# A change to a kernel

A Trainium2 kernel in Tile. Each change is traced through the code before it is run; then its result is given, and at the end why.

## The inputs

From the reference program:

~~~python
D_MODEL = 1024
BATCH = 1
SEQ = 512
DEPTH = 1
HEAD_DIM = 64
POOL_WINDOWS = (2, 4, 8, 16)
POOL_WIDTH = D_MODEL // 4
POOL_GROUP = POOL_WIDTH // len(POOL_WINDOWS)
RWKV_WIDTH = 3 * D_MODEL // 8
RWKV_HEADS = RWKV_WIDTH // HEAD_DIM
DECAY_LORA = 64
ICLR_LORA = 64
GATE_LORA = 128
VRES_LORA = 32
RWKV_GN_EPS = 64e-5
RWKV_COLS = 3 * RWKV_WIDTH + DECAY_LORA + ICLR_LORA + GATE_LORA
MLSTM_WIDTH = D_MODEL - POOL_WIDTH - RWKV_WIDTH
MLSTM_HEADS = MLSTM_WIDTH // HEAD_DIM
MLSTM_CONV = 4
MLSTM_CHUNK = 64
MLSTM_COLS = 4 * MLSTM_WIDTH + 2 * MLSTM_HEADS
D_MIX = POOL_WIDTH + RWKV_WIDTH + MLSTM_WIDTH
D_IN = POOL_WIDTH + RWKV_COLS + MLSTM_COLS
N_EXPERTS = 32
TOP_K = 4
D_FF = D_MODEL
SWIGLU_LIMIT = 7.0
SWIGLU_ALPHA = 1.702
MOE_BLOCK = 256
LN_EPS = 1e-5
DEEPNORM_ALPHA = (2 * DEPTH) ** 0.25
DEEPNORM_BETA = (8 * DEPTH) ** -0.25
kernel_name = 'hybrid_pool_rwkv7_mlstm_moe_deepnorm'
F32 = jnp.float32
~~~

The reference program's inputs, by name, type and shape:

~~~text
x: float32 [1, 512, 1024]
w_in: float32 [1, 1024, 3212]
pool_w: float32 [1, 4, 64, 64]
pool_scale: float32 [1, 256]
rwkv_mu: float32 [1, 1408]
rwkv_w0: float32 [1, 384]
rwkv_w2: float32 [1, 64, 384]
rwkv_a0: float32 [1, 384]
rwkv_a2: float32 [1, 64, 384]
rwkv_g2: float32 [1, 128, 384]
rwkv_kk_scale: float32 [1, 384]
rwkv_ka: float32 [1, 384]
rwkv_rk: float32 [1, 6, 64]
rwkv_lnx_g: float32 [1, 384]
rwkv_lnx_b: float32 [1, 384]
rwkv_v0: float32 [0, 384]
rwkv_v1: float32 [0, 1024, 32]
rwkv_v2: float32 [0, 32, 384]
mlstm_conv_w: float32 [1, 4, 768]
mlstm_conv_b: float32 [1, 768]
mlstm_b_i: float32 [1, 6]
mlstm_b_f: float32 [1, 6]
mlstm_norm_g: float32 [1, 384]
w_out: float32 [1, 1024, 1024]
ln1_g: float32 [1, 1024]
ln1_b: float32 [1, 1024]
router_w: float32 [1, 1024, 32]
router_b: float32 [1, 32]
w_gate_up: float32 [1, 32, 1024, 2048]
b_gate_up: float32 [1, 32, 2048]
w_down: float32 [1, 32, 1024, 1024]
b_down: float32 [1, 32, 1024]
ln2_g: float32 [1, 1024]
ln2_b: float32 [1, 1024]
~~~

## The kernel

This version passes the check below. Parts that the changes do not touch are left out, as marked.

~~~python
import math
from contextlib import ExitStack
import numpy as np
import concourse.bass as bass
import concourse.tile as tile
from concourse import mybir
import concourse._compat as _compat
def _warn_once_fixed(msg, *args, **kwargs):
    kwargs.pop("level", None)
_compat.warn_once_per_call_stack = _warn_once_fixed
_compat.log.warn_once_per_call_stack = _warn_once_fixed
try:
    bass.log.warn_once_per_call_stack = _warn_once_fixed
except Exception:
    pass
F32 = mybir.dt.float32
F32R = mybir.dt.float32r
BF = mybir.dt.bfloat16
I32 = mybir.dt.int32
U32 = mybir.dt.uint32
AF = mybir.ActivationFunctionType
OP = mybir.AluOpType
AX = mybir.AxisListType
PSUM = bass.MemoryType.PSUM
DRAM = bass.MemoryType.DRAM
T, D, NT, NK = 512, 1024, 4, 8
NE, FF = 32, 1024
KAPPA = math.exp(-0.5)
ALPHA = 2.0 ** 0.25
CAP = 96
OB = 104
PADROWS = 128
CONST_W = {}
def _consts():
    P = np.arange(128)
# ... lines 36 to 42 left out
    sel = np.zeros((128, 3, 128))
# ... lines 44 to 56 left out
    cols["iota32"] = np.tile(np.arange(32)[None], (128, 1))
# ... lines 58 to 69 left out
CONSTS, CAT = _consts()
PROWS = [("mu", 11), ("w0", 3), ("a0", 3), ("kks", 3), ("ka", 3), ("rk", 3),
# ... lines 72 to 76 left out
NPR = _n
SLOTS = {"x": (2048, 4), "r": (2048, 10), "t": (2064, 4), "v": (2048, 3)}
WC = 520
class Trunk:
    def __init__(self, ctx, tc, a):
        self.ctx, self.tc, self.nc, self.a = ctx, tc, tc.nc, a
    def setup(self):
        nc, tc, a = self.nc, self.tc, self.a
        self.cp = cp = self.ctx.enter_context(tc.tile_pool(name="const", bufs=1))
        self.dp = self.ctx.enter_context(tc.tile_pool(name="dram", bufs=1, space=DRAM))
        self.ident = cp.tile([128, 128], F32, name="ident")
        nc.scalar.dma_start(self.ident, a["consts"][:, 0:128])
        self.C = cp.tile([128, CONSTS.shape[1] - 128], F32, name="cst")
        nc.scalar.dma_start(self.C, a["consts"][:, 128:])
        self.c = {k: self.C[:, o - 128:o - 128 + n] for k, (o, n) in CAT.items() if k != "ident"}
        self.wd = self.dp.tile([6, T], F32, name="wd")
        self.tab = self.dp.tile([NE * 512, 2], F32, name="tab")
        self.hd = self.dp.tile([T + PADROWS, D], F32, name="hd")
        self.yd = self.dp.tile([T + PADROWS, D], F32, name="yd")
    def params(self):
        nc, a, cp = self.nc, self.a, self.sp
        prow = cp.tile([NPR, 128], F32, name="prow")
        for key, src in (("mu", a["rwkv_mu"]), ("w0", a["rwkv_w0"]), ("a0", a["rwkv_a0"]),
                         ("kks", a["rwkv_kk_scale"]), ("ka", a["rwkv_ka"]), ("rk", a["rwkv_rk"]),
                         ("cw", a["mlstm_conv_w"]), ("cb", a["mlstm_conv_b"]), ("ps", a["pool_scale"])):
# ... lines 102 to 106 left out
        self.pc = cp.tile([128, NPR], F32, name="pcol")
        nc.vector.tensor_copy(self.pc, p[:, :NPR])
        self.omm = cp.tile([128, 11], F32, name="omm")
        nc.vector.tensor_scalar(self.omm, self.col("mu", 0, 11), -1.0, 1.0, OP.mult, OP.add)
        self.half = cp.tile([128, 9], F32, name="half")
        for i, key in enumerate(("w0", "a0", "ka")):
            nc.vector.tensor_scalar(self.half[:, 3 * i:3 * i + 3], self.col(key, 0, 3), 0.5, None, OP.mult)
    def slot(self, tag, name, dt=F32):
        n, bufs = SLOTS[tag]
        return (self.vp if tag == "v" else self.gp).tile([128, n], dt, name=name, tag=tag, bufs=bufs)
    def col(self, key, j, n=1):
        return self.pc[:, PAT[key] + j:PAT[key] + j + n]
    def bank(self, tag="ps"):
        return self.ps.tile([128, 512], F32, name=tag, tag=tag, bufs=4 if tag == "ps" else 2)
    def split(self, src, hi, lo, eng=None):
        nc = self.nc
        nc.scalar.activation(hi, src, AF.Copy)
        return (eng or nc.vector).tensor_tensor(lo, src, hi, OP.subtract)
    def wtiles(self, k, n):
        return [self.wp.tile([128, WC], dt, name=nm, tag=nm, bufs=self.wbufs[nm])[:, :k * n].rearrange("p (k c) -> p k c", k=k)
                for nm, dt in (("wraw", F32), ("whi", F32R), ("wlo", F32R))]
    def bcast(self, t, src, n):
        return self.nc.scalar.dma_start(t, bass.AP(tensor=src.tensor, offset=src.offset, ap=[[0, 128], [1, n]]))
# ... lines 130 to 147 left out
    def load_w(self, c0, n, m, eng=None):
        src = self.a["w_in"].rearrange("(k p) c -> p k c", p=128)
        out = []
        for q in range(0, NK, m):
            raw, hi, lo = self.wtiles(m, n)
            self.nc.sync.dma_start(raw, src[:, q:q + m, c0:c0 + n])
            self.split(raw, hi, lo, eng)
            out += [(hi[:, k], lo[:, k]) for k in range(m)]
        return out
    def inproj_T(self, c0, eng=None):
        nc = self.nc
        w = self.load_w(c0, 128, 4, eng)
        p = self.bank("pi")
        for k in range(NK):
            xh, xl = self.xhi[k // 4][:, k % 4], self.xlo[k // 4][:, k % 4]
            hi, lo = w[k]
            nc.tensor.matmul(p, hi, xh, start=(k == 0), stop=False)
            nc.tensor.matmul(p, hi, xl, start=False, stop=False)
            nc.tensor.matmul(p, lo, xh, start=False, stop=(k == NK - 1))
        return p
# ... lines 168 to 215 left out
    def ml_gates(self):
        nc = self.nc
        raw, hi, lo = self.wtiles(NK, 38)
        src = self.a["w_in"].rearrange("(k p) c -> p k c", p=128)
        bias = self.sp.tile([38, 1], F32, name="gbias")
# ... lines 221 to 234 left out
        m, w, one = (s2[0:6, q * 512:q * 512 + 512] for q in range(3))
        QT = s2[:, 1536:2048]
# ... lines 237 to 244 left out
        nc.scalar.activation(ab, ab, AF.Exp, scale=-1.0)
# ... lines 246 to 263 left out
            nc.tensor.matmul(p[:, 4 * j:4 * j + 4], self.c["sel"][0:6, j * 128:j * 128 + 128], wl, start=True, stop=True)
        self.cdec = self.sp.tile([128, 3, 4], F32, name="cdec")
# ... lines 266 to 269 left out
        self.Q = self.sp.tile([128, 4, 4, 6], F32, name="Q")
        nc.vector.tensor_copy(self.Q, p.rearrange("p (i q r) -> p i q r", i=4, q=4)[:, :, :, 0:6])
    def ml_ready(self):
        nc = self.nc
        self.Cb = [z[:, 1536:1926].rearrange("p (j v) -> p j v", j=3) for z in self.sqk]
        self.CF = self.sV1[:, 1560:1950].rearrange("p (j v) -> p j v", j=3)
        for z in self.sqk:
            nc.gpsimd.memset(z[:, 1536:1926], 0.0)
    def ml_scores(self, i):
# ... lines 279 to 281 left out
        DW = s[:, 0:768].rearrange("p (h t) -> p h t", h=6)
        ke = s[:, 768:1152].rearrange("p (h v) -> p h v", h=6)
        nc.sync.dma_start(DW, bass.AP(tensor=self.wd.tensor, offset=self.wd.offset + i * 128, ap=[[0, 128], [T, 6], [1, 128]]))
# ... lines 285 to 301 left out
    def ml_state(self, i, s, st):
        nc = self.nc
        t = slice(i * 128, i * 128 + 128)
        DW = s[:, 0:768].rearrange("p (h t) -> p h t", h=6)
# ... lines 306 to 341 left out
        yf, dn = s[:, 768:1152], s[:, 1152:1158]
# ... lines 343 to 356 left out
    def rsqrt(self, y, v, t):
        nc = self.nc
        nc.vector.tensor_scalar(y.bitcast(I32), v.bitcast(I32), 1, None, OP.logical_shift_right)
        nc.vector.tensor_scalar(y.bitcast(I32), y.bitcast(I32), -1, 0x5F3759DF, OP.mult, OP.add)
        for _ in range(3):
            nc.vector.scalar_tensor_tensor(t, y, -0.5, y, OP.mult, OP.mult)
            nc.vector.tensor_tensor(t, t, v, OP.mult)
            nc.vector.scalar_tensor_tensor(y, t, 1.5, y, OP.add, OP.mult)
    def head_norm(self, src, dst, eps):
        nc, sm = self.nc, self.sp
        st = sm.tile([128, 6, 6], F32, name="bst", bufs=2)
        mv = sm.tile([128, 6, 2], F32, name="bmv", bufs=2)
        rs = sm.tile([128, 4, 6], F32, name="brs", bufs=2)
# ... lines 370 to 377 left out
    def pool(self):
        nc, c = self.nc, self.c
        s0 = self.slot("v", "pbd")
        bd = s0[:, 0:256].rearrange("p (j c) -> p j c", j=2)
# ... lines 382 to 385 left out
        self.yp = self.sp.tile([128, 512], F32, name="yp")
# ... lines 387 to 410 left out
    def shift_mix(self, p, j, dst):
        nc = self.nc
        nc.scalar.activation(dst, p, AF.Copy, scale=self.omm[:, j:j + 1])
        nc.vector.scalar_tensor_tensor(dst[:, 1:], p[:, :T - 1], self.col("mu", j), dst[:, 1:], OP.mult, OP.add)
    def rwkv_lora(self):
# ... lines 416 to 422 left out
        self.one = self.sp.tile([128, 4, 129], BF, name="one")
# ... lines 424 to 428 left out
        nc.scalar.activation(self.gd, self.gd, AF.Tanh, scale=0.5)
# ... lines 430 to 437 left out
        self.rt = [sv[:, 1536:2048], sb[:, 1536:2048]]
        self.R = []
# ... lines 440 to 447 left out
        self.bon = self.sp.tile([128, NT, 3, 2], F32, name="bon")
        self.bonT = self.sp.tile([128, 512], F32, name="bonT")
        nc.gpsimd.memset(self.bonT, 0.0)
        self.Fs = self.sp.tile([128, 3, NT], F32, name="Fs")
# ... lines 452 to 456 left out
    def rwkv_prep(self, j):
        nc, c = self.nc, self.c
        h = self.half
        def proj(n):
            return self.inproj_T(256 + {"r": 0, "k": 384, "v": 768}[n] + 128 * j, nc.gpsimd if j else None)
# ... lines 462 to 473 left out
        mid = self.sp.tile([128, 4, 1], F32, name="mid", bufs=2)
        nc.vector.tensor_copy(mid, cs[:, :, 64:65])
        nc.vector.tensor_tensor(cs, cs, mid.to_broadcast([128, 4, 129]), OP.subtract)
        nc.scalar.activation(E, cs, AF.Exp, scale=-KAPPA)
        nc.scalar.activation(Ei, cs, AF.Exp, scale=KAPPA)
# ... lines 479 to 484 left out
        nc.scalar.activation(kk, k, AF.Square, scale=self.col("kks", j))
# ... lines 486 to 499 left out
        rt = self.rt[j]
# ... lines 501 to 508 left out
        ktt = s1[:, 1032:1544]
        def flip(src, dst, eng):
            p = self.bank()
            for i in range(NT):
                nc.tensor.transpose(p[:, i * 128:(i + 1) * 128], src[:, i * 128:(i + 1) * 128], self.ident)
            (nc.scalar.activation(dst, p.rearrange("p (i c) -> p i c", i=NT), AF.Copy) if eng else
             nc.vector.tensor_copy(dst, p.rearrange("p (i c) -> p i c", i=NT)))
# ... lines 516 to 530 left out
    def rwkv_scores(self, j):
        nc, c = self.nc, self.c
        at, bt, kt, cj = self.pj[j]
        rt = self.rt[j]
        for i in range(NT):
            ti = slice(i * 128, i * 128 + 128)
            tm = self.sp.tile([128, 2, 2, 128], F32, name="mkv", bufs=2)
# ... lines 538 to 557 left out
    def rwkv_base(self):
# ... lines 559 to 564 left out
        md, xd = (self.dp.tile([128, 24, 32], F32, name=n) for n in ("md", "xd"))
# ... lines 566 to 582 left out
        for q in range(4):
            (nc.scalar if q % 2 else nc.sync).dma_start(quad(xd)[q], xb[24 * q:24 * q + 24])
        nc.sync.dma_start(xtc, xd)
        nc.vector.transpose(sb[:, 1280:2048], sb[:, 512:1280])
        self.base_out = (xtc, xc)
    def after(self, ins, what):
        self.tc.add_manual_dep(ins.ins, what.ins.name, mybir.DependencyInfo(mybir.DependencyClass.NoSync, mybir.DependencyReason.DATA),
                               reason="storage")
    def rwkv_base_out(self):
        nc = self.nc
        xtc, xc = self.base_out
        self.XT, self.X = [], []
        sx = self.slot("x", "X")
        self.after(nc.gpsimd.memset(sx[0:64, :1536], 0.0), self.m_ins)
        self.lnxb = self.w2t
        self.bcast(self.lnxb, self.a["rwkv_lnx_b"], 384)
        for q2 in range(2):
            s1 = self.slot("x", "XT")
            self.after(nc.gpsimd.memset(s1[:, :1536], 0.0), self.m_ins)
            for ii in range(2):
                i = 2 * q2 + ii
                XT = s1[:, ii * 768:ii * 768 + 768].rearrange("p (h t) -> p h t", h=6)
                X = sx[:, i * 384:i * 384 + 384].rearrange("p (h t) -> p h t", h=6)
                for q in range(4):
                    b = slice(32 * q, 32 * q + 32)
                    nc.scalar.activation(XT[b, :, b], xtc[b, 6 * i:6 * i + 6], AF.Copy)
                    if q < 2:
                        nc.vector.tensor_copy(X[b, :, b], xc[b, 6 * i:6 * i + 6])
                self.XT.append(XT)
                self.X.append(X)
        self.yb = sx
        p = self.bank()
        for i in range(NT):
            nc.tensor.transpose(p[:, i * 128:i * 128 + 128], self.bonT[:, i * 128:i * 128 + 128], self.ident)
        nc.scalar.activation(self.bon, p.rearrange("p (i j h) -> p i j h", i=NT, j=4)[:, :, 0:3, 0:2], AF.Copy)
    def rwkv_inv(self, i):
        nc = self.nc
        X, XT, M, R = self.X[i], self.XT[i], self.M[i][0], self.R[i]
        xtc, xc = (z[:, 6 * i:6 * i + 6] for z in self.base_out)
        W = R.rearrange("p h c -> p (h c)").rearrange("p (k h c) -> p k h c", k=2, h=6)
        m = M.rearrange("p h t -> p (h t)")
        AT = m[:, 0:384].rearrange("p (j t) -> p j t", j=3)
        U = m[:, 384:768].rearrange("p (h v) -> p h v", h=6)
        YB = self.yb[:, 384 * i:384 * i + 384].rearrange("p (h v) -> p h v", h=6)
        for b in (0, 64):
            lo, hi = slice(b, b + 32), slice(b + 32, b + 64)
            YA = YB[:, :, 0:32] if b else self.yb[:, 1536 + 256 * (i % 2):1728 + 256 * (i % 2)].rearrange("p (h v) -> p h v", h=6)
# ... lines 630 to 642 left out
        lo, hi = slice(0, 64), slice(64, 128)
# ... lines 644 to 665 left out
    def rwkv_chain(self, i, st, w):
        nc = self.nc
        W, AT, U, _ = w
        yrk = self.M[i][2]
        if i == 0:
            U = W[:, 1]
# ... lines 672 to 691 left out
        py = self.bank()
# ... lines 693 to 717 left out
    def prod3(self, o, x, w, first, last):
        nc = self.nc
        nc.tensor.matmul(o, x[0], w[0], start=first, stop=False)
        nc.tensor.matmul(o, x[0], w[1], start=False, stop=False)
        nc.tensor.matmul(o, x[1], w[0], start=False, stop=last)
# ... lines 723 to 755 left out
    def out_second_weights(self):
# ... lines 757 to 759 left out
        for z in range(2):
            for q, k in enumerate((2, 3, 4)):
                raw = self.wp.tile([128, WC], F32, name="wraw", tag="wraw", bufs=self.wbufs["wraw"])[:, :512]
# ... lines 763 to 768 left out
        for t, n in ((self.lng, "ln1_g"), (self.lnb, "ln1_b")):
            src = self.a[n]
            d = nc.scalar.dma_start(t, bass.AP(tensor=src.tensor, offset=src.offset, ap=[[0, 128], [1, D]]))
            self.after(d, self.gate_ins)
        self.rw = self.sp.tile([128, NK, NE], F32, name="rw")
        nc.scalar.dma_start(self.rw, self.a["router_w"].rearrange("(k p) e -> p k e", p=128))
        self.rb = self.sp.tile([128, NE], F32, name="rb")
        self.bcast(self.rb, self.a["router_b"], NE)
    def layer_norm(self, sm, r, g, b):
        nc = self.nc
        st = sm.tile([128, 2, 6], F32, name="lst", bufs=2)
        mv = sm.tile([128, 8], F32, name="lmv", bufs=2)
        for q in range(2):
            nc.vector.bn_stats(st[:, q], r[:, 512 * q:512 * q + 512])
        nc.vector.bn_aggr(mv[:, 0:2], st)
        nc.vector.tensor_scalar(mv[:, 2:3], mv[:, 1:2], 1e-5, None, OP.add)
        self.rsqrt(mv[:, 3:4], mv[:, 2:3], mv[:, 4:5])
        nc.vector.scalar_tensor_tensor(mv[:, 5:6], mv[:, 0:1], -1.0, mv[:, 3:4], OP.mult, OP.mult)
        for q in range(2):
            c = slice(512 * q, 512 * q + 512)
            nc.scalar.activation(r[:, c], r[:, c], AF.Identity, bias=mv[:, 5:6], scale=mv[:, 3:4])
            nc.vector.tensor_tensor(r[:, c], r[:, c], g[:, c], OP.mult)
            (nc.gpsimd if q else nc.vector).tensor_tensor(r[:, c], r[:, c], b[:, c], OP.add)
    def out_second(self, i, mixr):
        nc, sp, c = self.nc, self.sp, self.c
        mr = [self.wp.tile([128, WC], F32R, name=nm, tag=nm, bufs=self.wbufs[nm])[:, :384].rearrange("p (k t) -> p k t", k=3) for nm in ("whi", "wlo")]
# ... lines 795 to 808 left out
    def out_route(self, i):
        nc, sp, c = self.nc, self.sp, self.c
# ... lines 811 to 814 left out
        ah = s[:, 1024:2048]
        for q in range(2):
            p = self.bank()
            for k in range(4):
                nc.tensor.transpose(p[:, k * 128:k * 128 + 128], r[:, (4 * q + k) * 128:(4 * q + k) * 128 + 128], self.ident)
            nc.scalar.activation(hT[:, 4 * q:4 * q + 4], p.rearrange("p (k t) -> p k t", k=4), AF.Copy)
        nc.scalar.activation(ah, r, AF.Copy, scale=ALPHA)
        nc.scalar.dma_start(self.yd[t], ah)
        p = self.bank()
        for k in range(NK):
            o = 32 * (k % 4)
            nc.tensor.matmul(p[o:o + 32, 0:128], self.rw[:, k], hT[:, k], start=(k < 4), stop=(k >= 4))
        lt = sp.tile([128, 128], F32, name="lt")
        nc.vector.tensor_copy(lt, p[:, 0:128])
        p = self.bank()
        nc.tensor.transpose(p[:, 0:128], lt, self.ident)
        lg = sp.tile([128, NE], F32, name="lg", bufs=2)
        nc.vector.reduce_sum(lg, p[:, 0:128].rearrange("p (c e) -> p e c", c=4), axis=AX.X)
        nc.vector.tensor_tensor(lg, lg, self.rb, OP.add)
        v8 = sp.tile([128, 8], F32, name="v8", bufs=2)
        i8 = sp.tile([128, 8], U32, name="i8", bufs=2)
        nc.vector.max(v8, lg)
        nc.vector.max_index(i8, v8, lg)
        rt = sp.tile([128, 32], F32, name="rt", bufs=2)
        idx, ex, dest = rt[:, 0:4], rt[:, 4:8], rt[:, 8:12]
        pay = rt[:, 16:24].rearrange("p (k c) -> p k c", k=4)
        nm, sm = rt[:, 12:13], rt[:, 13:14]
        nc.vector.tensor_copy(idx, i8[:, 0:4])
        nc.vector.tensor_scalar(nm, v8[:, 0:1], -1.0, None, OP.mult)
        nc.scalar.activation(ex, v8[:, 0:4], AF.Exp, bias=nm, accum_out=sm)
        nc.vector.reciprocal(sm, sm)
        nc.vector.tensor_scalar(pay[:, :, 1], ex, sm, None, OP.mult)
        nc.vector.tensor_copy(pay[:, :, 0], c["tok"][:, i:i + 1].to_broadcast([128, 4]))
        oh = sp.tile([128, 4, NE], F32, name="oh", bufs=2)
        nc.vector.tensor_tensor(oh, c["iota32"].unsqueeze(1).to_broadcast([128, 4, NE]), idx.unsqueeze(2).to_broadcast([128, 4, NE]), OP.is_equal)
        nc.vector.reduce_sum(self.mk[i], oh.rearrange("p k e -> p e k"), axis=AX.X)
        nc.vector.tensor_copy(self.mkb[i], self.mk[i])
        p = self.bank()
        for ii in range(i):
            nc.tensor.matmul(p[:, :NE], self.onesb, self.mkb[ii], start=(ii == 0), stop=False)
        nc.tensor.matmul(p[:, :NE], self.trib, self.mkb[i], start=(i == 0), stop=True)
        nc.vector.tensor_tensor(oh, oh, p[:, :NE].unsqueeze(1).to_broadcast([128, 4, NE]), OP.mult)
        nc.vector.reduce_sum(dest, oh, axis=AX.X)
        nc.vector.scalar_tensor_tensor(dest, idx, 512.0, dest, OP.mult, OP.add)
        di = sp.tile([128, 4], I32, name="di", bufs=2)
        nc.vector.tensor_copy(di, dest)
        for k in range(4):
            st = nc.gpsimd.indirect_dma_start(out=self.tab, out_offset=bass.IndirectOffsetOnAxis(ap=di[:, k:k + 1], axis=0),
                                              in_=pay[:, k], in_offset=None)
            for o in self.tabw:
                self.tc.declare_no_dep(st.ins, o.ins, reason="rows of another slot")
            self.tabw.append(st)
    def routing_setup(self):
        nc, sp, c = self.nc, self.sp, self.c
        self.onesb = sp.tile([128, 128], BF, name="onesb")
        nc.gpsimd.memset(self.onesb, 1.0)
        self.trib = sp.tile([128, 128], BF, name="trib")
        nc.vector.tensor_copy(self.trib, c["mask2"][:, 0:128])
        m = sp.tile([128, NT, NE], F32, name="mk")
        mb = sp.tile([128, NT, NE], BF, name="mkb")
        self.mk = [m[:, i] for i in range(NT)]
        self.mkb = [mb[:, i] for i in range(NT)]
        self.tabw = []
        s = self.slot("t", "tabi")
        v = s[0:NE, 0:1024].rearrange("p (s c) -> p s c", c=2)
        nc.gpsimd.iota(v[:, :, 0], pattern=[[0, 4], [1, 128]], base=T, channel_multiplier=0, allow_small_or_imprecise_dtypes=True)
        nc.gpsimd.memset(v[:, :, 1], 0.0)
        nc.gpsimd.dma_start(self.tab.rearrange("(e s) c -> e (s c)", e=NE), s[0:NE, 0:1024])
        nc.gpsimd.memset(s[:, 1024:2048], 0.0)
        nc.gpsimd.dma_start(self.hd[T:T + PADROWS], s[:, 1024:2048])
        nc.gpsimd.dma_start(self.yd[T:T + PADROWS], s[:, 1024:2048])
    def tables(self):
        nc, sp, cp, c = self.nc, self.sp, self.cp, self.c
        tt = sp.tile([NE, CAP, 2], F32, name="tt")
# ... lines 889 to 898 left out
        self.gidx = cp.tile([CAP, NE], I32, name="gidx")
        self.sidx = cp.tile([128, 2, NE], I32, name="sidx")
        self.gate = cp.tile([128, 2, NE], F32, name="gate")
# ... lines 902 to 909 left out
        self.cnti = cp.tile([128, NE], I32, name="cnti")
        nc.vector.tensor_copy(self.cnti, p[:, :NE])
        mx = sp.tile([128, 1], F32, name="mx")
        nc.vector.reduce_max(mx, p[:, :NE], axis=AX.X)
        self.mxi = cp.tile([128, 1], I32, name="mxi")
        nc.vector.tensor_copy(self.mxi, mx)
    def moe_pools(self, ctx):
        tc = self.tc
        self.nchunk = 0
        self.mw = ctx.enter_context(tc.tile_pool(name="moe", bufs=1, reuse_waits="tile"))
        self.ring = ctx.enter_context(tc.tile_pool(name="ring", bufs=1, reuse_waits="tile"))
        self.mps = ctx.enter_context(tc.tile_pool(name="mps", bufs=1, space=PSUM))
    def moe_biases(self):
        nc, a, mw = self.nc, self.a, self.mw
        raw = mw.tile([128, 2304], F32, name="glu")
        bg, bd = a["b_gate_up"], a["b_down"]
        src = lambda b, o, ap: bass.AP(tensor=b.tensor, offset=b.offset + o, ap=ap)
        for s in range(2):
            r = slice(64 * s, 64 * s + 64)
            for q in range(2):
                nc.scalar.dma_start(raw[r, 512 * q:512 * q + 512], src(bg, 1024 * q, [[2048, NE], [512, 2], [1, 512]]))
            nc.scalar.dma_start(raw[r, 1024:1536], src(bd, 0, [[512, 2 * NE], [1, 512]]))
        for q in range(2):
            nc.scalar.dma_start(raw[:, 1536 + 256 * q:1792 + 256 * q], src(bg, 1024 * q, [[2048, NE], [256, 4], [1, 256]]))
        nc.scalar.dma_start(raw[:, 2048:2304], src(bd, 0, [[256, 4 * NE], [1, 256]]))
        hi = mw.tile([128, 2304], F32R, name="bhi")
        lo = mw.tile([128, 768], F32R, name="blo")
        nc.scalar.activation(hi, raw, AF.Copy)
        nc.vector.tensor_tensor(hi[64:128, 0:1536], raw[64:128, 0:1536], hi[64:128, 0:1536], OP.subtract)
        nc.vector.tensor_tensor(lo, raw[:, 1536:], hi[:, 1536:], OP.subtract)
        self.b0 = [hi[:, 0:512], hi[:, 512:1024], hi[:, 1024:1536]]
        self.b2 = [[hi[:, 1536:2048], lo[:, 0:512]], [hi[:, 2048:2304], lo[:, 512:768]]]
    def chunk(self):
        n = self.nchunk % (18 + self.nring)
        tag = "r" if n < 10 else "t" if n < 14 else "x" if n < 18 else "e"
        self.nchunk += 1
        if tag == "e":
            w = self.ring.tile([128, 2048], F32, name="wc", tag="wc", bufs=self.nring)
        else:
            w = self.slot(tag, "wc")[:, 0:2048]
        return w, (self.m_ins if tag == "r" else self.ring_ins) if self.nchunk <= 18 else None
    def load(self, dst, src, gate):
        i = self.nc.sync.dma_start(dst, src)
        if gate is not None:
            self.after(i, gate)
    def load_gu(self, e):
        out = []
        for k in range(NK):
            w, gate = self.chunk()
            self.load(w, self.a["w_gate_up"][e, k * 128:(k + 1) * 128], gate)
            out.append(w)
        return out
    def load_dn(self, e):
        out = []
        for k in range(0, NK, 2):
            w, gate = self.chunk()
            self.load(w.rearrange("p (k c) -> p k c", k=2), self.a["w_down"][e, k * 128:(k + 2) * 128].rearrange("(k p) c -> p k c", p=128), gate)
            out += [w[:, 0:1024], w[:, 1024:2048]]
        return out
    def expert_gather(self, e):
        x = self.mw.tile([128, D], F32, name="xg", bufs=2)
        self.nc.gpsimd.indirect_dma_start(out=x[0:CAP], out_offset=None, in_=self.hd,
                                          in_offset=bass.IndirectOffsetOnAxis(ap=self.gidx[:, e:e + 1], axis=0))
        return x
    def tbank(self):
        return self.mps.tile([128, 512], F32, name="tr", tag="tr", bufs=3)
    def expert_xT(self, e, x):
        nc = self.nc
        xT = self.mw.tile([128, NK, CAP], F32, name="xT", bufs=2)
        for q in range(2):
            p = self.tbank()
            for k in range(4):
                nc.tensor.transpose(p[:, k * CAP:k * CAP + CAP], x[0:CAP, (4 * q + k) * 128:(4 * q + k) * 128 + 128], self.ident[0:CAP, 0:CAP])
            nc.scalar.activation(xT[:, 4 * q:4 * q + 4], p[:, :4 * CAP].rearrange("p (k t) -> p k t", k=4), AF.Copy)
        sel = self.mw.tile([128, 2, 128], F32R, name="sel", bufs=3)
        nc.vector.tensor_scalar(sel[:, 0], self.c["bsel0"], 2.0 * e, None, OP.is_equal)
        nc.vector.tensor_scalar(sel[:, 1], self.c["bsel2"], 4.0 * e, None, OP.is_equal)
        return xT, sel
    def gu(self, xT, sel):
        p = [self.mps.tile([128, 512], F32, name=f"gu{q}") for q in range(3)]
        mm = self.nc.tensor.matmul
        for q in range(2):
            mm(p[q], sel[:, 0], self.b0[q], start=True, stop=False)
            mm(p[2], sel[:, 1], self.b2[0][q], start=(q == 0), stop=False)
        return p
    def gu_mm(self, p, k, xT, w):
        mm = self.nc.tensor.matmul
        w4 = w.rearrange("p (s c f) -> p c s f", s=2, c=4)
        for q in range(2):
            for h in range(2):
                mm(p[q][64 * h:64 * h + 64], xT[:, k, 0:64], w[:, 1024 * q + 512 * h:1024 * q + 512 * h + 512], start=False, stop=(k == NK - 1))
        for c in range(4):
            mm(p[2][32 * c:32 * c + 32], xT[:, k, 64:96], w4[:, c], start=False, stop=(k == NK - 1))
    def swiglu(self, p):
        nc = self.nc
        t = self.mw.tile([128, 2304], F32, name="glu")
        sg, ln, out = t[:, 0:768], t[:, 768:1536], t[:, 1536:2304]
        for o, n, g, l in ((0, 512, p[0], p[1]), (512, 256, p[2][:, 0:256], p[2][:, 256:512])):
            c = slice(o, o + n)
            nc.vector.tensor_scalar(out[:, c], g, 7.0, None, OP.min)
            nc.scalar.activation(sg[:, c], out[:, c], AF.Sigmoid, scale=1.702)
            nc.vector.tensor_scalar(ln[:, c], l, 7.0, -7.0, OP.min, OP.max)
            nc.vector.scalar_tensor_tensor(out[:, c], ln[:, c], 1.0, out[:, c], OP.add, OP.mult)
            nc.vector.tensor_tensor(out[:, c], out[:, c], sg[:, c], OP.mult)
        return out
    def swiglu_T(self, t):
        nc = self.nc
        aT = self.mw.tile([128, 6, 128], F32, name="aT", bufs=2)
        for z0, n in ((0, 4), (4, 2)):
            p = self.tbank()
            for z in range(n):
                nc.tensor.transpose(p[:, z * 128:z * 128 + 128], t[:, (z0 + z) * 128:(z0 + z) * 128 + 128], self.ident)
            nc.scalar.activation(aT[:, z0:z0 + n], p[:, 0:128 * n].rearrange("p (z t) -> p z t", z=n), AF.Copy)
        return aT
    def dn(self, e, aT, sel, wd):
        nc, mm = self.nc, self.nc.tensor.matmul
        p0 = self.mps.tile([128, 512], F32, name="dn0")
        p2 = self.mps.tile([128, 512], F32, name="dn2")[:, 0:256]
        mm(p0, sel[:, 0], self.b0[2], start=True, stop=False)
        for q in range(2):
            mm(p2, sel[:, 1], self.b2[1][q], start=(q == 0), stop=False)
        for k in range(NK):
            for h in range(2):
                mm(p0[64 * h:64 * h + 64], aT[:, k % 4, 64 * (k // 4):64 * (k // 4) + 64], wd[k][:, 512 * h:512 * h + 512], start=False, stop=(k == NK - 1))
            for c in range(4):
                mm(p2[32 * c:32 * c + 32], aT[:, 4 + k % 2, 32 * (k // 2):32 * (k // 2) + 32], wd[k][:, 256 * c:256 * c + 256], start=False, stop=(k == NK - 1))
        sts = []
        for g, p in enumerate((p0, p2)):
            n = 512 >> g
            o = self.mw.tile([128, n], F32, name=f"eo{g}")
            nc.scalar.activation(o, p, AF.Copy, scale=self.gate[:, g, e:e + 1])
            sts.append(nc.gpsimd.indirect_dma_start(out=self.yd.rearrange("t (c f) -> (t c) f", f=n),
                                                    out_offset=bass.IndirectOffsetOnAxis(ap=self.sidx[:, g, e:e + 1], axis=0),
                                                    in_=o, in_offset=None, compute_op=OP.add))
        self.tc.declare_no_dep(sts[1].ins, sts[0].ins, reason="rows of other slots")
    def experts(self):
        self.moe_biases()
        xs = {0: self.expert_gather(0)}
        xT = {0: self.expert_xT(0, xs[0])}
        xs[1] = self.expert_gather(1)
        wg, pend = self.load_gu(0), None
        for e in range(NE):
            w = wg
            t, sel = xT.pop(e)
            p = self.gu(t, sel)
            for k in range(NK):
                self.gu_mm(p, k, t, w[k])
                if k == 3:
                    if e + 1 < NE:
                        xT[e + 1] = self.expert_xT(e + 1, xs.pop(e + 1))
                        wg = self.load_gu(e + 1)
                    wd = self.load_dn(e)
                    if e + 2 < NE:
                        xs[e + 2] = self.expert_gather(e + 2)
            a = self.swiglu(p)
            if pend:
                self.dn(*pend)
            pend = (e, self.swiglu_T(a), sel, wd)
        self.dn(*pend)
    def overflow(self):
        nc, tc = self.nc, self.tc
        most = nc.values_load(self.mxi[0:1, 0:1], min_val=0, max_val=T)
        with tc.If(most > CAP):
            with ExitStack() as ctx:
                pool = ctx.enter_context(tc.tile_pool(name="ov", bufs=1))
                wp = ctx.enter_context(tc.tile_pool(name="ovw", bufs=4))
                ps = ctx.enter_context(tc.tile_pool(name="ovp", bufs=1, space=PSUM))
                one = pool.tile([1, OB], F32, name="one1")
                nc.vector.memset(one, 1.0)
                with tc.For_i(0, NE, 1) as e:
                    n = nc.values_load(self.cnti[0:1, bass.ds(e, 1)], min_val=0, max_val=T)
                    for b in range((T - CAP) // OB):
                        with tc.If(n > CAP + b * OB):
                            self.overflow_block(pool, wp, ps, one, e, CAP + b * OB)
    def overflow_block(self, pool, wp, ps, one, e, s0):
        nc, a = self.nc, self.a
        de = bass.ds(e, 1)
        tb = pool.tile([OB, 2], F32, name="otb")
        nc.sync.dma_start(tb, self.tab.rearrange("(e s) c -> e s c", e=NE)[de, s0:s0 + OB].rearrange("o s c -> (o s) c"))
        ti = pool.tile([OB, 1], I32, name="oti")
        nc.vector.tensor_copy(ti, tb[:, 0:1])
        x = pool.tile([OB, D], F32, name="ox")
        nc.gpsimd.indirect_dma_start(out=x, out_offset=None, in_=self.hd, in_offset=bass.IndirectOffsetOnAxis(ap=ti[:, 0:1], axis=0))
        bb = pool.tile([1, 3 * D], F32, name="obb")
        nc.sync.dma_start(bb[:, 0:2 * D], a["b_gate_up"][de])
        nc.sync.dma_start(bb[:, 2 * D:], a["b_down"][de])
        def flip(src, name):
            dst = pool.tile([128, NK, OB], F32, name=name)
            for q in range(2):
                p = ps.tile([128, 512], F32, name="otr", tag="otr", bufs=2)
                for k in range(4):
                    nc.tensor.transpose(p[:, k * OB:k * OB + OB], src[:, (4 * q + k) * 128:(4 * q + k) * 128 + 128], self.ident[0:OB, 0:OB])
                nc.vector.tensor_copy(dst[:, 4 * q:4 * q + 4], p[:, :4 * OB].rearrange("p (k t) -> p k t", k=4))
            return dst
        def product(xT, w, n, boff):
            p = [ps.tile([OB, 512], F32, name=f"op{q}") for q in range(n // 512)]
            for k in range(NK):
                wt = wp.tile([128, 2 * D], F32, name="ow")[:, :n]
                nc.sync.dma_start(wt, w[de, k * 128:(k + 1) * 128].rearrange("o p c -> (o p) c"))
                for q in range(n // 512):
                    nc.tensor.matmul(p[q], xT[:, k], wt[:, 512 * q:512 * q + 512], start=(k == 0), stop=False)
            for q in range(n // 512):
                nc.tensor.matmul(p[q], one, bb[:, boff + 512 * q:boff + 512 * q + 512], start=False, stop=True)
            return p
        p = product(flip(x, "oxT"), a["w_gate_up"], 2 * D, 0)
        act = pool.tile([OB, D], F32, name="oact")
        sg = pool.tile([OB, 512], F32, name="osg")
        ln = pool.tile([OB, 512], F32, name="oln")
# ... lines 1118 to 1124 left out
        p = product(flip(act, "oaT"), a["w_down"], D, 2 * D)
        o = pool.tile([OB, D], F32, name="oo")
# ... lines 1127 to 1130 left out
    def tail(self, out):
        nc, tc, a = self.nc, self.tc, self.a
        with tc.tile_pool(name="tail", bufs=1, reuse_waits="tile") as tp:
            g = tp.tile([128, D], F32, name="g2")
            b = tp.tile([128, D], F32, name="b2")
            self.bcast(g, a["ln2_g"], D)
            self.bcast(b, a["ln2_b"], D)
            for i in range(NT):
                t = slice(i * 128, i * 128 + 128)
                r = tp.tile([128, D], F32, name="yt", bufs=4)
# ... lines 1141 to 1143 left out
def trunk(tc, a, out):
    nc = tc.nc
    with ExitStack() as ctx:
# ... lines 1147 to 1149 left out
        with ExitStack() as c0:
            t.gp = c0.enter_context(tc.tile_pool(name="gp", bufs=1))
            with ExitStack() as c1:
                t.sp = c1.enter_context(tc.tile_pool(name="small", bufs=1))
                t.wp = c1.enter_context(tc.tile_pool(name="wp", bufs=1))
                t.vp = c1.enter_context(tc.tile_pool(name="vp", bufs=1))
                t.ps = c1.enter_context(tc.tile_pool(name="psum", bufs=1, space=PSUM))
# ... lines 1157 to 1202 left out
NAMES = ['x', 'w_in', 'pool_w', 'pool_scale', 'rwkv_mu', 'rwkv_w0', 'rwkv_w2', 'rwkv_a0', 'rwkv_a2', 'rwkv_g2',
# ... lines 1204 to 1206 left out
def kernel(**inputs):
    import concourse.bacc as bacc
    from concourse.bass_utils import run_bass_kernel_spmd
    nc = bacc.Bacc("TRN2", target_bir_lowering=False, num_devices=1)
    arrays = {n: np.ascontiguousarray(np.asarray(inputs[n])[0]) for n in NAMES}
    arrays["consts"] = CONSTS
    args = {n: nc.dram_tensor(n, a.shape, mybir.dt.from_np(a.dtype), kind="ExternalInput").ap() for n, a in arrays.items()}
    out = nc.dram_tensor("out", (T, D), F32, kind="ExternalOutput").ap()
    with tile.TileContext(nc) as tc:
        trunk(tc, args, out)
    r = run_bass_kernel_spmd(nc, [arrays], core_ids=[0])
    return r.results[0]["out"].reshape(1, T, D)
~~~

## The check

Each version is built for the chip and then run in the instruction-level simulator with its race detector on. The run must end, and the outputs must be finite and agree with the reference within bounds. A version can fail by a data race, a semaphore race, a deadlock, NaN or inf, wrong values, a read of memory that it has not written, or a refusal by the build. The simulator fills memory that was never written with NaN and refuses most reads of bytes that still belong to an earlier tile. Tile gives a tile its slot at its first write; tiles of one tag take their slots in the order in which the code first writes them, while other ready work may be reordered; a deadlock over slots is found when the kernel is built.

## Change 1, to the kernel above

~~~diff
--- before.py
+++ after.py
@@ -534,7 +534,7 @@
         rt = self.rt[j]
         for i in range(NT):
             ti = slice(i * 128, i * 128 + 128)
-            tm = self.sp.tile([128, 2, 2, 128], F32, name="mkv", bufs=2)
+            tm = self.sp.tile([128, 2, 2, 128], F32, name="mkv", tag="mkv", bufs=2)
             mab, mrb, yrk, _ = self.M[i]
             for hh in range(2):
                 hd = 2 * j + hh
@@ -772,6 +772,9 @@
             self.after(d, self.gate_ins)
         self.rw = self.sp.tile([128, NK, NE], F32, name="rw")
         nc.scalar.dma_start(self.rw, self.a["router_w"].rearrange("(k p) e -> p k e", p=128))
+        self.bdn = self.sp.tile([128, 256], F32, name="bdn")
+        b = self.a["b_down"]
+        nc.scalar.dma_start(self.bdn, bass.AP(tensor=b.tensor, offset=b.offset, ap=[[256, 4], [D, NE], [1, 256]]))
         self.rb = self.sp.tile([128, NE], F32, name="rb")
         self.bcast(self.rb, self.a["router_b"], NE)
     def layer_norm(self, sm, r, g, b):
@@ -818,13 +821,12 @@
             for k in range(4):
                 nc.tensor.transpose(p[:, k * 128:k * 128 + 128], r[:, (4 * q + k) * 128:(4 * q + k) * 128 + 128], self.ident)
             nc.scalar.activation(hT[:, 4 * q:4 * q + 4], p.rearrange("p (k t) -> p k t", k=4), AF.Copy)
-        nc.scalar.activation(ah, r, AF.Copy, scale=ALPHA)
-        nc.scalar.dma_start(self.yd[t], ah)
         p = self.bank()
         for k in range(NK):
             o = 32 * (k % 4)
             nc.tensor.matmul(p[o:o + 32, 0:128], self.rw[:, k], hT[:, k], start=(k < 4), stop=(k >= 4))
-        lt = sp.tile([128, 128], F32, name="lt")
+        z = sp.tile([128, 2, 2, 128], F32, name="mkv", tag="mkv", bufs=2).rearrange("p a b c -> p (a b) c")
+        lt, oh, ge = z[:, 0], *(z[:, q].rearrange("p (k e) -> p k e", k=4) for q in (1, 2))
         nc.vector.tensor_copy(lt, p[:, 0:128])
         p = self.bank()
         nc.tensor.transpose(p[:, 0:128], lt, self.ident)
@@ -835,7 +837,7 @@
         i8 = sp.tile([128, 8], U32, name="i8", bufs=2)
         nc.vector.max(v8, lg)
         nc.vector.max_index(i8, v8, lg)
-        rt = sp.tile([128, 32], F32, name="rt", bufs=2)
+        rt = sp.tile([128, 32], F32, name="rt", bufs=4)
         idx, ex, dest = rt[:, 0:4], rt[:, 4:8], rt[:, 8:12]
         pay = rt[:, 16:24].rearrange("p (k c) -> p k c", k=4)
         nm, sm = rt[:, 12:13], rt[:, 13:14]
@@ -845,10 +847,10 @@
         nc.vector.reciprocal(sm, sm)
         nc.vector.tensor_scalar(pay[:, :, 1], ex, sm, None, OP.mult)
         nc.vector.tensor_copy(pay[:, :, 0], c["tok"][:, i:i + 1].to_broadcast([128, 4]))
-        oh = sp.tile([128, 4, NE], F32, name="oh", bufs=2)
         nc.vector.tensor_tensor(oh, c["iota32"].unsqueeze(1).to_broadcast([128, 4, NE]), idx.unsqueeze(2).to_broadcast([128, 4, NE]), OP.is_equal)
         nc.vector.reduce_sum(self.mk[i], oh.rearrange("p k e -> p e k"), axis=AX.X)
         nc.vector.tensor_copy(self.mkb[i], self.mk[i])
+        nc.gpsimd.tensor_tensor(ge, oh, pay[:, :, 1].unsqueeze(2).to_broadcast([128, 4, NE]), OP.mult)
         p = self.bank()
         for ii in range(i):
             nc.tensor.matmul(p[:, :NE], self.onesb, self.mkb[ii], start=(ii == 0), stop=False)
@@ -856,7 +858,7 @@
         nc.vector.tensor_tensor(oh, oh, p[:, :NE].unsqueeze(1).to_broadcast([128, 4, NE]), OP.mult)
         nc.vector.reduce_sum(dest, oh, axis=AX.X)
         nc.vector.scalar_tensor_tensor(dest, idx, 512.0, dest, OP.mult, OP.add)
-        di = sp.tile([128, 4], I32, name="di", bufs=2)
+        di = sp.tile([128, 4], I32, name="di", bufs=4)
         nc.vector.tensor_copy(di, dest)
         for k in range(4):
             st = nc.gpsimd.indirect_dma_start(out=self.tab, out_offset=bass.IndirectOffsetOnAxis(ap=di[:, k:k + 1], axis=0),
@@ -864,6 +866,16 @@
             for o in self.tabw:
                 self.tc.declare_no_dep(st.ins, o.ins, reason="rows of another slot")
             self.tabw.append(st)
+        nc.vector.reduce_sum(lt[:, 0:NE], ge.rearrange("p k e -> p e k"), axis=AX.X)
+        nc.vector.tensor_copy(ge, lt[:, 0:NE].unsqueeze(1).to_broadcast([128, 4, NE]))
+        p = self.bank()
+        nc.tensor.transpose(p[:, 0:128], z[:, 2], self.ident)
+        nc.scalar.activation(lt, p[:, 0:128], AF.Copy)
+        for q in range(4):
+            p, k, f = self.bank(), slice(32 * q, 32 * q + 32), slice(256 * q, 256 * q + 256)
+            nc.tensor.matmul(p[:, 0:256], lt[k], self.bdn[k], start=True, stop=True)
+            nc.vector.scalar_tensor_tensor(ah[:, f], r[:, f], ALPHA, p[:, 0:256], OP.mult, OP.add)
+        nc.scalar.dma_start(self.yd[t], ah)
     def routing_setup(self):
         nc, sp, c = self.nc, self.sp, self.c
         self.onesb = sp.tile([128, 128], BF, name="onesb")
@@ -920,25 +932,20 @@
         self.ring = ctx.enter_context(tc.tile_pool(name="ring", bufs=1, reuse_waits="tile"))
         self.mps = ctx.enter_context(tc.tile_pool(name="mps", bufs=1, space=PSUM))
     def moe_biases(self):
-        nc, a, mw = self.nc, self.a, self.mw
+        nc, mw, b = self.nc, self.mw, self.a["b_gate_up"]
         raw = mw.tile([128, 2304], F32, name="glu")
-        bg, bd = a["b_gate_up"], a["b_down"]
-        src = lambda b, o, ap: bass.AP(tensor=b.tensor, offset=b.offset + o, ap=ap)
-        for s in range(2):
-            r = slice(64 * s, 64 * s + 64)
-            for q in range(2):
-                nc.scalar.dma_start(raw[r, 512 * q:512 * q + 512], src(bg, 1024 * q, [[2048, NE], [512, 2], [1, 512]]))
-            nc.scalar.dma_start(raw[r, 1024:1536], src(bd, 0, [[512, 2 * NE], [1, 512]]))
+        src = lambda q, w: bass.AP(tensor=b.tensor, offset=b.offset + 1024 * q, ap=[[2048, NE], [w, 1024 // w], [1, w]])
         for q in range(2):
-            nc.scalar.dma_start(raw[:, 1536 + 256 * q:1792 + 256 * q], src(bg, 1024 * q, [[2048, NE], [256, 4], [1, 256]]))
-        nc.scalar.dma_start(raw[:, 2048:2304], src(bd, 0, [[256, 4 * NE], [1, 256]]))
-        hi = mw.tile([128, 2304], F32R, name="bhi")
-        lo = mw.tile([128, 768], F32R, name="blo")
-        nc.scalar.activation(hi, raw, AF.Copy)
-        nc.vector.tensor_tensor(hi[64:128, 0:1536], raw[64:128, 0:1536], hi[64:128, 0:1536], OP.subtract)
-        nc.vector.tensor_tensor(lo, raw[:, 1536:], hi[:, 1536:], OP.subtract)
-        self.b0 = [hi[:, 0:512], hi[:, 512:1024], hi[:, 1024:1536]]
-        self.b2 = [[hi[:, 1536:2048], lo[:, 0:512]], [hi[:, 2048:2304], lo[:, 512:768]]]
+            for s in range(2):
+                nc.scalar.dma_start(raw[64 * s:64 * s + 64, 512 * q:512 * q + 512], src(q, 512))
+            nc.scalar.dma_start(raw[:, 1024 + 256 * q:1280 + 256 * q], src(q, 256))
+        hi = mw.tile([128, 1536], F32R, name="bhi")
+        lo = mw.tile([128, 512], F32R, name="blo")
+        nc.scalar.activation(hi, raw[:, 0:1536], AF.Copy)
+        nc.vector.tensor_tensor(hi[64:128, 0:1024], raw[64:128, 0:1024], hi[64:128, 0:1024], OP.subtract)
+        nc.vector.tensor_tensor(lo, raw[:, 1024:1536], hi[:, 1024:1536], OP.subtract)
+        self.b0 = [hi[:, 0:512], hi[:, 512:1024]]
+        self.b2 = [hi[:, 1024:1536], lo]
     def chunk(self):
         n = self.nchunk % (18 + self.nring)
         tag = "r" if n < 10 else "t" if n < 14 else "x" if n < 18 else "e"
@@ -981,7 +988,7 @@
             for k in range(4):
                 nc.tensor.transpose(p[:, k * CAP:k * CAP + CAP], x[0:CAP, (4 * q + k) * 128:(4 * q + k) * 128 + 128], self.ident[0:CAP, 0:CAP])
             nc.scalar.activation(xT[:, 4 * q:4 * q + 4], p[:, :4 * CAP].rearrange("p (k t) -> p k t", k=4), AF.Copy)
-        sel = self.mw.tile([128, 2, 128], F32R, name="sel", bufs=3)
+        sel = self.mw.tile([128, 2, 128], F32R, name="sel", bufs=2)
         nc.vector.tensor_scalar(sel[:, 0], self.c["bsel0"], 2.0 * e, None, OP.is_equal)
         nc.vector.tensor_scalar(sel[:, 1], self.c["bsel2"], 4.0 * e, None, OP.is_equal)
         return xT, sel
@@ -990,16 +997,20 @@
         mm = self.nc.tensor.matmul
         for q in range(2):
             mm(p[q], sel[:, 0], self.b0[q], start=True, stop=False)
-            mm(p[2], sel[:, 1], self.b2[0][q], start=(q == 0), stop=False)
+            mm(p[2], sel[:, 1], self.b2[q], start=(q == 0), stop=False)
         return p
     def gu_mm(self, p, k, xT, w):
         mm = self.nc.tensor.matmul
         w4 = w.rearrange("p (s c f) -> p c s f", s=2, c=4)
-        for q in range(2):
-            for h in range(2):
-                mm(p[q][64 * h:64 * h + 64], xT[:, k, 0:64], w[:, 1024 * q + 512 * h:1024 * q + 512 * h + 512], start=False, stop=(k == NK - 1))
-        for c in range(4):
-            mm(p[2][32 * c:32 * c + 32], xT[:, k, 64:96], w4[:, c], start=False, stop=(k == NK - 1))
+        def low():
+            for q in range(2):
+                for h in range(2):
+                    mm(p[q][64 * h:64 * h + 64], xT[:, k, 0:64], w[:, 1024 * q + 512 * h:1024 * q + 512 * h + 512], start=False, stop=(k == NK - 1))
+        def high():
+            for c in range(4):
+                mm(p[2][32 * c:32 * c + 32], xT[:, k, 64:96], w4[:, c], start=False, stop=(k == NK - 1))
+        for f in ((high, low) if k % 2 else (low, high)):
+            f()
     def swiglu(self, p):
         nc = self.nc
         t = self.mw.tile([128, 2304], F32, name="glu")
@@ -1021,18 +1032,19 @@
                 nc.tensor.transpose(p[:, z * 128:z * 128 + 128], t[:, (z0 + z) * 128:(z0 + z) * 128 + 128], self.ident)
             nc.scalar.activation(aT[:, z0:z0 + n], p[:, 0:128 * n].rearrange("p (z t) -> p z t", z=n), AF.Copy)
         return aT
-    def dn(self, e, aT, sel, wd):
+    def dn(self, e, aT, wd):
         nc, mm = self.nc, self.nc.tensor.matmul
         p0 = self.mps.tile([128, 512], F32, name="dn0")
         p2 = self.mps.tile([128, 512], F32, name="dn2")[:, 0:256]
-        mm(p0, sel[:, 0], self.b0[2], start=True, stop=False)
-        for q in range(2):
-            mm(p2, sel[:, 1], self.b2[1][q], start=(q == 0), stop=False)
         for k in range(NK):
-            for h in range(2):
-                mm(p0[64 * h:64 * h + 64], aT[:, k % 4, 64 * (k // 4):64 * (k // 4) + 64], wd[k][:, 512 * h:512 * h + 512], start=False, stop=(k == NK - 1))
-            for c in range(4):
-                mm(p2[32 * c:32 * c + 32], aT[:, 4 + k % 2, 32 * (k // 2):32 * (k // 2) + 32], wd[k][:, 256 * c:256 * c + 256], start=False, stop=(k == NK - 1))
+            def low():
+                for h in range(2):
+                    mm(p0[64 * h:64 * h + 64], aT[:, k % 4, 64 * (k // 4):64 * (k // 4) + 64], wd[k][:, 512 * h:512 * h + 512], start=(k == 0), stop=(k == NK - 1))
+            def high():
+                for c in range(4):
+                    mm(p2[32 * c:32 * c + 32], aT[:, 4 + k % 2, 32 * (k // 2):32 * (k // 2) + 32], wd[k][:, 256 * c:256 * c + 256], start=(k == 0), stop=(k == NK - 1))
+            for f in ((high, low) if k % 2 else (low, high)):
+                f()
         sts = []
         for g, p in enumerate((p0, p2)):
             n = 512 >> g
@@ -1064,7 +1076,7 @@
             a = self.swiglu(p)
             if pend:
                 self.dn(*pend)
-            pend = (e, self.swiglu_T(a), sel, wd)
+            pend = (e, self.swiglu_T(a), wd)
         self.dn(*pend)
     def overflow(self):
         nc, tc = self.nc, self.tc
@@ -1090,9 +1102,8 @@
         nc.vector.tensor_copy(ti, tb[:, 0:1])
         x = pool.tile([OB, D], F32, name="ox")
         nc.gpsimd.indirect_dma_start(out=x, out_offset=None, in_=self.hd, in_offset=bass.IndirectOffsetOnAxis(ap=ti[:, 0:1], axis=0))
-        bb = pool.tile([1, 3 * D], F32, name="obb")
-        nc.sync.dma_start(bb[:, 0:2 * D], a["b_gate_up"][de])
-        nc.sync.dma_start(bb[:, 2 * D:], a["b_down"][de])
+        bb = pool.tile([1, 2 * D], F32, name="obb")
+        nc.sync.dma_start(bb, a["b_gate_up"][de])
         def flip(src, name):
             dst = pool.tile([128, NK, OB], F32, name=name)
             for q in range(2):
@@ -1101,17 +1112,18 @@
                     nc.tensor.transpose(p[:, k * OB:k * OB + OB], src[:, (4 * q + k) * 128:(4 * q + k) * 128 + 128], self.ident[0:OB, 0:OB])
                 nc.vector.tensor_copy(dst[:, 4 * q:4 * q + 4], p[:, :4 * OB].rearrange("p (k t) -> p k t", k=4))
             return dst
-        def product(xT, w, n, boff):
+        def product(xT, w, n, b):
             p = [ps.tile([OB, 512], F32, name=f"op{q}") for q in range(n // 512)]
             for k in range(NK):
                 wt = wp.tile([128, 2 * D], F32, name="ow")[:, :n]
                 nc.sync.dma_start(wt, w[de, k * 128:(k + 1) * 128].rearrange("o p c -> (o p) c"))
                 for q in range(n // 512):
-                    nc.tensor.matmul(p[q], xT[:, k], wt[:, 512 * q:512 * q + 512], start=(k == 0), stop=False)
-            for q in range(n // 512):
-                nc.tensor.matmul(p[q], one, bb[:, boff + 512 * q:boff + 512 * q + 512], start=False, stop=True)
+                    nc.tensor.matmul(p[q], xT[:, k], wt[:, 512 * q:512 * q + 512], start=(k == 0), stop=(b is None and k == NK - 1))
+            if b is not None:
+                for q in range(n // 512):
+                    nc.tensor.matmul(p[q], one, b[:, 512 * q:512 * q + 512], start=False, stop=True)
             return p
-        p = product(flip(x, "oxT"), a["w_gate_up"], 2 * D, 0)
+        p = product(flip(x, "oxT"), a["w_gate_up"], 2 * D, bb)
         act = pool.tile([OB, D], F32, name="oact")
         sg = pool.tile([OB, 512], F32, name="osg")
         ln = pool.tile([OB, 512], F32, name="oln")
@@ -1122,7 +1134,7 @@
             nc.vector.tensor_scalar(ln, p[2 + q], 7.0, -7.0, OP.min, OP.max)
             nc.vector.scalar_tensor_tensor(ln, ln, 1.0, t, OP.add, OP.mult)
             nc.vector.tensor_tensor(t, ln, sg, OP.mult)
-        p = product(flip(act, "oaT"), a["w_down"], D, 2 * D)
+        p = product(flip(act, "oaT"), a["w_down"], D, None)
         o = pool.tile([OB, D], F32, name="oo")
         for q in range(2):
             nc.vector.tensor_scalar(o[:, 512 * q:512 * q + 512], p[q], tb[:, 1:2], None, OP.mult)
~~~

### Trace

1. The hunks in order.
- `rwkv_scores`: `tm` gets the explicit tag `mkv`, 2 slots of 2048 B.
- `out_second_weights`: new `bdn` [128, 256] fp32, loaded from `b_down`.
- `out_route`: the early `ah` write and `yd` store go. `lt`, `oh` and `ge` become columns of one `mkv` tile `z`. `rt` and `di` go to 4 slots. Added: a GpSimd product into `ge`, a transpose, four K=32 matmuls, and the `yd` store at the end.
- `moe_biases`: the down bias is dropped; `hi` is 1536 wide, `lo` 512.
- `expert_xT`: `sel` goes from 3 slots to 2.
- `gu`, `gu_mm`: `b2[q]` index; `low` and `high` swap on odd k.
- `dn`: the bias matmuls go, `start=(k == 0)`, same swap.
- `experts`: `sel` leaves `pend`.
- `overflow_block`: `bb` is 2·D wide; the down product has no bias.

2. Does the `bdn` load match its reader? The pattern `[[256, 4], [D, NE], [1, 256]]` yields row 32q + e = `b_down[e, 256q:256q+256]`. The last element is 768 + 31·1024 + 255 = 32767, the final one of 32·1024. The count 4·32·256 equals 128·256. Whether `out_second_weights` precedes `out_route` is decided in `trunk`, left out; `self.rw` is created in the same function and read in `out_route`, so the call order covers `bdn` too.

3. The layout of `z`. After `"p a b c -> p (a b) c"` it is [128, 4, 128]. `lt` is columns 0:128, `oh` 128:256, `ge` 256:384; columns 384:512 are never touched. First writes: `lt` by `tensor_copy(lt, p[:, 0:128])`, `oh` by the `is_equal` product, `ge` by `nc.gpsimd.tensor_tensor(ge, oh, ...)`. Each is written in full before its first read.

4. Can `mkv` deadlock? Each `out_route(i)` takes one slot; the last reader is the fourth new matmul on `lt[k]`. Trip 0 and trip 1 hold the two slots, trip 2 needs the release of trip 0, which depends on nothing in trip 2. `tm` lives within one trip of `rwkv_scores`, and routing needs the mixer output that those scores feed; its readers are left out. No cycle appears in the printed lines.

5. The GpSimd product. Operands `ge`, `oh` and `pay[:, :, 1]` are all SBUF fp32, legal for that engine. It reads `oh` as the one-hot, and `nc.vector.tensor_tensor(oh, oh, p[:, :NE]...)` overwrites `oh` later in program order. Both touch the tile `z`, so Tile adds the wait. The `declare_no_dep` calls name only the scatter DMAs. `ge[t, k, e]` is therefore the gate of choice k at expert e.

6. The gate matrix. `reduce_sum(lt[:, 0:NE], ge...)` gives G[t, e], after the earlier transpose has read `lt`. The copy back makes `ge[t, q, e]` = G[t, e] for q = 0..3; source columns 0:32 and destination 256:384 are disjoint. Transposing `z[:, 2]` gives row 32q + e, column t, and ScalarE copies all 128 columns into `lt`.

7. The four new matmuls. For q = 0: `lt[0:32]` against `bdn[0:32]`, K = 32, M = 128, N = 256. For q = 3: partitions 96:128, features 768:1024. Both operands start on the same partition, among the 0/32/64/96 that the Trainium skill, "TensorE: Matmul & The Clock Gate", lists for tile positions. These are four different row tiles; could two write one bank together? The Trainium skill, "PSUM — Partial Sum Buffer", warns that this collides. The line `p, k, f = self.bank(), ...` takes a fresh tile per q, and tag `ps` has 4 slots. Two live tiles hold different banks, and a reused slot waits for the VectorE read, which waits for its matmul.

8. Bank lifetimes in `ps`. The position bank is last read by the `oh` product, the transpose bank by the ScalarE copy into `lt`. Each q bank is freed by its own `scalar_tensor_tensor`, whose other input `r` already exists. No holder waits on a later allocation. That instruction has one PSUM input and one SBUF input, and the four slices cover `ah` 0:1024 with ALPHA·r + Σe G·b_down.

9. The moved `yd` store. It is still issued inside `out_route`, so it precedes the expert scatters in program order, and `yd` is a tracked DRAM tile. Removing the early pair drops no other wait. Does another line read `ah` early? `ah = s[:, 1024:2048]` is defined after the lines left out in `out_route`, and no printed line reads it before the new writes.

10. Is the sum unchanged? Before, each slot added gate·(act·W + b). Now gate·b is added once per token for all four choices, and both `dn` and the overflow product omit it. Tokens in overflow slots are covered too, since G does not depend on slot position. Pad slots carry gate 0 and need no bias.

11. `moe_biases`. Writes cover `raw` columns 0:512 and 512:1024 on both halves (32·2 = 64 rows each), then 1024:1280 and 1280:1536 (32·4 = 128 rows). The copy reads `raw[:, 0:1536]`, exactly that range. `b2[0]` is the high part with gate columns then linear columns, `b2[1]` the low part, as `b2[0][q]` was. The source patterns reproduce the old ones for w = 512 and w = 256.

12. `sel` with 2 slots. `sel(0)` is written before the loop and last read in `gu` of e = 0. `sel(1)` is written at k = 3 of e = 0, `sel(2)` at k = 3 of e = 1, taking the slot of `sel(0)`. At e = 30, `sel(31)` takes the slot of `sel(29)`. `dn` no longer reads it, so at most two are live.

13. The swap in `gu_mm`. All use `start=False` onto banks seeded in `gu`; each region still receives k = 0..7 in order, and all have K = 128 from partition 0.

14. `dn` with `start=(k == 0)` on several groups per bank. Does one start clear another's bits? The PSUM page gives the cleared region as the bank on the quadrants written. In `dn0`, h = 0 writes partitions 0:64 and h = 1 writes 64:128. In `dn2`, c writes 32c:32c+32. Every group owns its quadrants. At k = 0 each overwrites, k = 1..7 add, k = 7 stops. `dn0` is fully written, and `p2` is read only at columns 0:256, which all four groups write.

15. Overflow `product`. With `b` None, `stop` falls on k = 7; with `bb`, q = 3 reads columns 1536:2048, the end of the tile.

16. Space. In the small pool: `bdn` +1024 B, `rt` +256 B, `di` at most +64 B, against `lt` −512 B and `oh` −1024 B, a net drop. The MoE pool shrinks. PSUM tags are unchanged.

17. Weighing. No fault was found in indices, first writes, slots or accumulation flags. The riskiest new access is the group of four row-tile matmuls, including the operands at partition 96; the per-q `self.bank()` closes the bank conflict. Next is `start=(k == 0)` in `dn`, closed by the quadrant-aligned output slices. The version is expected to pass.

Verdict before the run: it passes the check (chance of passing: 82 in 100).

### Result

The version failed with a data race.

~~~text
RaceCondition: Single-core race (core 0)
READ(yd_67) without proper synchronization with prior op WRITE(yd_67) that updates DMASW4_49 to 64, but this READ only waited on DMASW4_49 >= 48. Both are SDMA packets (numbered per (queue, engine) ring, over the whole run, in the order their producers registered them): prior is packet #28 on SWDGE queue 0 (qPoolDynamic) engine 6; current is packet #30 on SWDGE queue 0 (qPoolDynamic) engine 2: different SDMA engines of one queue, and nothing but a waited semaphore orders packets across engines. Remedy: wait the earlier DMA's semaphore before issuing the later one, or keep every packet of one d [cut]
Prior Instruction I-4420 :  PL DMACopy wait:S[Activation_49]>=357 out=[dt.float32@yd_67_set:[[512, 1280], [1, 512]]] in=[dt.float32@eo0_4416_set:[[512, 128], [1, 512]], dt.int32@sidx_3823_set+1:[[64, 128], [1, 1]], R[Pool_last_index_4418]] queue=qPoolDynamic mode=Copy oob_is_err=True cce_op=AluOpType.add single_packet=False ant_dge_precooked=False  update:S[DMASW4_49]+=16
Current Instruction I-4622 :  PL DMACopy wait:S[Activation_49]>=364 out=[dt.float32@yd_67_set:[[256, 2560], [1, 256]]] in=[dt.float32@eo1_4618_set:[[256, 128], [1, 256]], dt.int32@sidx_3823_set+34:[[64, 128], [1, 1]], R[Pool_last_index_4620]] queue=qPoolDynamic mode=Copy oob_is_err=True cce_op=AluOpType.add single_packet=False ant_dge_precooked=False  update:S[DMASW6_49]+=16
~~~

## Trying a fix

Both instructions are accumulating scatters into `yd`. Index column 1 makes the prior one `g=0` of expert 1; column 34 = 32 + 2 makes the current one `g=1` of expert 2. The latter's queue had seen DMASW4_49 reach 48, not the prior's 64. The exemption in `dn` drops the edge from an expert's `g=1` to its `g=0`, the only one that carried the wait for expert 1, so safety needed `g=0` issued first. The swap in `dn` runs `high` before `low` at k = 7, so `p2` finishes first and its scatter likely overtakes. Activation counts 357 and 364 differ by 7; eight per expert in written order would give 9. The repair chosen supplies a wait independent of issue order: drop the exemption. Restoring the k order would leave it to scheduling. The message's remedy is cut.

~~~diff
--- before.py
+++ after.py
@@ -1054,5 +1054,4 @@
                                                     out_offset=bass.IndirectOffsetOnAxis(ap=self.sidx[:, g, e:e + 1], axis=0),
                                                     in_=o, in_offset=None, compute_op=OP.add))
-        self.tc.declare_no_dep(sts[1].ins, sts[0].ins, reason="rows of other slots")
     def experts(self):
         self.moe_biases()
~~~

Every `g=1` scatter now waits for its own `g=0`, which waits for the previous expert's scatters, so all accumulations into `yd` form one chain whatever finishes first. No tile, slot or byte is added, and the new edges follow program order, so no deadlock is expected. The alternating k order stays. The exemptions over `tab` share the pattern, but the run got past them. A later fault in the tail or wrong values could still show. Chance of passing: 88 in 100.

The patched version passed the check.

The run confirms that a real wait between the two scatters closes the race; the patched version was not run on a chip. The likely overtaking was not tested alone. The patch adds more order than needed: `g=0` and `g=1` of one expert write different slots' rows, and their overlap is given up. The exemptions over `self.tabw` in `out_route` stay unmended: with them, the wait for the first fill of `tab` likely rests on issue order.

## Why change 1 failed

Rule (message; Trainium skill, "DMA: Bandwidth & Descriptors"): across engines, sharing a queue does not order two DMAs; a waited completion semaphore does. Within one ring a later packet's write does come after an earlier packet's read, but a read or a write after an earlier write is not ordered there either, and an accumulating scatter both reads and writes its rows. Before the change, the last `dn0` matmuls preceded those of `dn2`, so `sts[0]` likely issued first, and its wait on earlier writers covered `sts[1]` behind it.

A chip could give wrong values: a token in slots 0..63 of one expert and 64..95 of the next has its row updated by both, and that skill page says that a write landing between another accumulate's read and write of the same bytes is lost.

The trace in hindsight. Step 1 recorded "same swap" for `dn`, but step 14 tested only the accumulation flags and the written columns ("Every group owns its quadrants") and never asked which of `dn0` and `dn2` now finishes first. No step asked how the two `compute_op=OP.add` scatters below that loop are ordered from one expert to the next; step 9 named the expert scatters only as following the `yd` store. Step 5 noted "The `declare_no_dep` calls name only the scatter DMAs" and dropped the matter; step 9 leaned on "`yd` is a tracked DRAM tile" without checking the edge removed on that tile.

The assumption was that the scatters keep their written order. The exemption's reason, "rows of other slots", holds within one expert only, and the patched version no longer relies on it. The recounted numbers in steps 2, 11, 12 and 16 are right. The trace named no fault, the runs showed no second one, and step 17's forecast was wrong.

To carry over. When a change reorders the producers of two DMAs that `declare_no_dep` separates, assume their issue order can flip. Then check that each of the two is still held by a semaphore wait, its own or that of an instruction that is sure to stay ahead of it on its queue, for every earlier DMA that writes bytes which it reads or writes.
